# A change to a kernel

A Trainium2 kernel in raw Bass. Each change is traced through the code before it is run; then its result is given, and at the end why.

## The inputs

From the reference program:

~~~python
D_MODEL = 1024
BATCH = 1
SEQ = 256
DEPTH = 1
HEAD_DIM = 64
BLOCK = 128
DIL_PATTERNS = ((128, 1), (512, 4), (2048, 16))
N_DIL_GROUPS = 3
DIL_HEADS_PER_GROUP = 8
DIL_HEADS = N_DIL_GROUPS * DIL_HEADS_PER_GROUP
DIL_WIDTH = DIL_HEADS * HEAD_DIM
DIL_MERGED = DIL_HEADS_PER_GROUP * HEAD_DIM
SWA_WINDOW = 128
SWA_Q_HEADS = 16
SWA_KV_HEADS = 2
SWA_Q_WIDTH = SWA_Q_HEADS * HEAD_DIM
SWA_KV_WIDTH = SWA_KV_HEADS * HEAD_DIM
IN_WIDTHS = (DIL_WIDTH, DIL_WIDTH, DIL_WIDTH, SWA_Q_WIDTH, SWA_KV_WIDTH, SWA_KV_WIDTH, D_MODEL, D_MODEL)
IN_WIDTH = sum(IN_WIDTHS)
MOE_GROUPS = 4
EXPERTS_PER_GROUP = 8
N_EXPERTS = MOE_GROUPS * EXPERTS_PER_GROUP
TOP_K = 2
D_EXPERT = 512
RMS_EPS = 1e-6
DEPTH_2 = 2
N_EVEN = (DEPTH_2 + 1) // 2
N_ODD = DEPTH_2 // 2
POOL_DIM = D_MODEL // 2
POOL_WINDOWS = (2, 4, 8, 16)
N_POOL_GROUPS = len(POOL_WINDOWS)
POOL_GROUP_DIM = POOL_DIM // N_POOL_GROUPS
MLA_HEADS = 8
QK_NOPE_DIM = 64
QK_ROPE_DIM = 32
QK_DIM = QK_NOPE_DIM + QK_ROPE_DIM
def setup_inputs(seed=0):
    out = dict(first_inputs(seed))
    for name, value in second_inputs(seed + 1).items():
        if name != "x":
            out[name + "_2"] = value
    return out
def setup_inputs(seed=0):
    import zlib
    import numpy as np
    out = dict(_drawn_inputs(seed))
    spreads = {}
    factors = {'b_group': 5.099,
     'b_router': 3.162,
     'ev_norm_2': 4.15,
     'ev_pool_scale_2': 4.615,
     'ev_q_norm_2': 8.0,
     'ev_kv_norm_2': 8.0,
     'od_norm_2': 6.097,
     'od_b_rgate_2': 8.0,
     'od_b_igate_2': 8.0,
     'xa_norm_x_2': 8.0,
     'xa_norm_mem_2': 8.0,
     'ffn_norm_2': 3.079,
     'final_norm_2': 2.782}
    for name, (base, spread) in spreads.items():
        noise = np.random.default_rng([zlib.crc32(name.encode()), seed]).standard_normal(out[name].shape)
        drawn = base * np.exp(spread * noise) if base else spread * noise
        out[name] = __import__('jax').numpy.asarray(drawn.astype(out[name].dtype))
    for name, factor in factors.items():
        out[name] = (out[name] * factor).astype(out[name].dtype)
    return out
~~~

## The kernel

This version passes the check below. Parts that the changes do not touch are left out, as marked.

~~~python
# ... lines 1 to 4 stand in the diff
F32 = mybir.dt.float32
F32R = mybir.dt.float32r
I32 = mybir.dt.int32
ALU = mybir.AluOpType
ACT = mybir.ActivationFunctionType
AX = mybir.AxisListType
P = 128
T = 256
D = 1024
DC = D // P
HD = 64
GROUPS = ((128, 1), (512, 4), (2048, 16))
DIL_HEADS = 8
# ... lines 18 to 23 left out
SLOTS = 64
TWICE = (PAIRS_OUT - 1) // P
# ... lines 26 to 31 left out
MLA_H, NOPE, ROPE, QK = 8, 64, 32, 96
XA_H, XA_HD = 4, 256
# ... lines 34 to 37 left out
HL = 3
UNIT = 2048
# ... lines 40 to 47 left out
def shape_constants():
# ... lines 49 to 56 left out
    first = np.concatenate([*pats, np.eye(P),
                            np.broadcast_to(np.arange(N_GRP, 0, -1), (P, N_GRP)),
                            np.broadcast_to(np.arange(N_EXP, 0, -1), (P, N_EXP))], 1).astype(np.float32)
# ... lines 60 to 72 left out
    second = np.concatenate([causal, swap, put.reshape(P, -1), freq,
# ... lines 74 to 80 left out
def build(nc, t, out):
    with ExitStack() as ctx:
        def sb(name, shape, dt=F32):
            return ctx.enter_context(nc.sbuf_tensor(name, shape, dt))
        def sem(name):
            return ctx.enter_context(nc.semaphore(name))
# ... lines 87 to 91 left out
        whi = [sb(f"whi{i}", [P, UNIT], F32R) for i in range(HL)]
        wlo = [sb(f"wlo{i}", [P, UNIT], F32R) for i in range(HL)]
        xh = sb("xh", [P, DC, T], F32R)
        xl = sb("xl", [P, DC, T], F32R)
# ... lines 96 to 105 left out
        ps = ctx.enter_context(nc.psum_tensor("ps", [P, 8, 512], F32))
        pat = c1[:, 0:1024].rearrange("p (g k) -> p g k", g=4)
        ident = c1[:, 1024:1152]
# ... lines 109 to 128 left out
        qs = chunks(36 * T, 8)
        ks, vs = chunks(44 * T, 1), area(45 * T, 2, P)
        sg = chunks(46 * T, 16)
        lg, logits = area(54 * T, 2, 36), area(55 * T, T)
        route = area(50 * T, PAIRS_OUT + P + N_EXP + 1)
        row_no, before = route[:, 0:PAIRS_OUT], route[:, PAIRS_OUT:PAIRS_OUT + P]
# ... lines 135 to 152 left out
        both = area(58 * T + 960, SLOTS)
# ... lines 154 to 187 left out
        raw_landed = [sem(f"raw_landed{i}") for i in range(RAW)]
        hi_ready, lo_ready, unit_used = sem("hi_ready"), sem("lo_ready"), sem("unit_used")
        lin_evac = [sem("lin_evac0"), sem("lin_evac1")]
        x_landed = [sem(f"x_landed{b}") for b in range(4)]
        consts_landed, second_landed = sem("consts_landed"), sem("second_landed")
        vec_landed, out_landed, x_again = sem("vec_landed"), sem("out_landed"), sem("x_again")
        ones_set = sem("ones_set")
        first_landed = [sem(f"first_landed{q}") for q in range(4)]
        first_hi, first_lo = sem("first_hi"), sem("first_lo")
        sq_ready, ss_ready, ms_ready, rstd_ready = sem("sq_ready"), sem("ss_ready"), sem("ms_ready"), sem("rstd_ready")
        h_ready, xh_ready, xl_ready = sem("h_ready"), sem("xh_ready"), sem("xl_ready")
        dve_step = sem("dve_step")
        silu_done, hid_ready, ah_ready, al_ready = (sem("silu_done"), sem("hid_ready"),
                                                                sem("ah_ready"), sem("al_ready"))
        att_scored, att_biased, att_max, att_exp, att_probs = (sem("att_scored"), sem("att_biased"), sem("att_max"),
                                                               sem("att_exp"), sem("att_probs"))
        att_turned, att_pt, att_mixed, att_out = sem("att_turned"), sem("att_pt"), sem("att_mixed"), sem("att_out")
        def sems(names):
            return [sem(n) for n in names.split()]
        route_grp, route_grp_exp, route_two, route_two_exp = sems("route_grp route_grp_exp route_two route_two_exp")
        ranks_go, ranks_mm, logits_turned, route_landed, moe_starts = sems(
            "ranks_go ranks_mm logits_turned route_landed moe_starts")
# ... lines 210 to 213 left out
        store_go = sem("store_go")
        r_silu, r_hid, r_hid_mm, r_hid_h, r_hid_l, r_y, y_stored, y_scaled, y_summed, y_turned = sems(
            "r_silu r_hid r_hid_mm r_hid_h r_hid_l r_y y_stored y_scaled y_summed y_turned")
        y_landed = [sem(f"y_landed{a}") for a in range(4)]
        x_summed, sums_there = sem("x_summed"), sem("sums_there")
# ... lines 219 to 229 left out
        pool_step = sem("pool_step")
        mem_again = sem("mem_again")
        lam_abs, lam_exp, lam_scale, lru_half, lru_r, lru_i, lru_x, lru_a, lru_kept, lru_t, lru_t_max, lru_root = sems(
            "lam_abs lam_exp lam_scale lru_half lru_r lru_i lru_x lru_a lru_kept lru_t lru_t_max lru_root")
        result = sem("result")
        units = []
        def kview(w):
            return w.rearrange("(k p) n -> p k n", p=P)
        def cut(w, kc, step, n=None):
# ... lines 239 to 245 left out
        u_in = cut(t["w_in"][0], DC, 256)
# ... lines 247 to 291 left out
        for w in ("od_w_rgate_2", "od_w_igate_2"):
            units.append((t[w][0].rearrange("h (k p) n -> p (h k) n", p=P), DC, 256))
# ... lines 294 to 297 left out
        trio0 = [0, ffn[0][1]]
        def wview(buf, u, kc, n):
            return buf[u % HL][:, 0:kc * n].rearrange("p (k n) -> p k n", k=kc)
# ... lines 301 to 308 stand in the diff
        def attention(kind, l=0):
# ... lines 310 to 318 stand in the diff
                            c = 4 * g + hh // 2
                            sc.append([(qd[lo:lo + HD, c, qt * P:qt * P + P], kd[lo:lo + HD, c, 0:nk])])
                            bi.append((g, float(sl[8 * g + hh]) * 8.0))
# ... lines 322 to 328 stand in the diff
                for c in range(8):
                    for qt in range(2):
                        nk = P * (qt + 1)
                        sc, bi, pv = [], [], []
                        for i in range(2):
                            h = 2 * c + i
                            kv = h // 8
                            kk = ks[:, 0, :] if kv == i else kswap[:, 0, :]
                            sc.append([(qs[HD * i:HD * i + HD, c, qt * P:qt * P + P], kk[HD * i:HD * i + HD, 0:nk])])
# ... lines 338 to 344 stand in the diff
                        nk = P * (qt + 1)
                        sc, pv = [], []
                        for i in range(2):
                            h = 2 * c + i
# ... lines 349 to 355 stand in the diff
                        sc = [[(xq[:, 2 * h + k, qt * P:qt * P + P], xk[:, 2 * h + k, :]) for k in range(2)]]
# ... lines 357 to 363 stand in the diff
        mem_sq, x_sq = chunks(8 * T, 8), chunks(24 * T, 8)
        ev_h = over("ev_h", 8 * T, [P, DC, T], F32R)
        ev_l = over("ev_l", 16 * T, [P, DC, T], F32R)
        first_rstd = area(42 * T, T)
        cosr, sinr, turns, spare = area(43 * T, T), area(44 * T, T), area(41 * T, T), area(42 * T, T)
# ... lines 369 to 371 left out
        mq, my = chunks(54 * T, 8), chunks(29 * T, 4)
        xq, xk = chunks(8 * T, 8), chunks(0, 8)
        xv = area(16 * T, 2, 1024)
        lgate, lxb, lxc = chunks(8 * T, 8), area(16 * T, 8, T + 4), chunks(25 * T, 8)
        lr, li, lrc = chunks(33 * T, 8), chunks(41 * T, 8), chunks(54 * T, 8)
# ... lines 377 to 383 stand in the diff
        lat, kv_scaled, kv_rstd, q_rstd = hbuf[:, 3:6, :], hbuf[:, 6:7, :], hbuf[:, 7, :], scr[:, 2048:2304]
        sil = [scr[:, 0:512], scr[:, 512:1024]]
        hid = [scr[:, 1024:1536], scr[:, 1536:2048]]
        lc_h, lc_l = over("lc_h", 41 * T, [P, 4, T], F32R), over("lc_l", 45 * T, [P, 4, T], F32R)
        og_h, og_l = over("og_h", 54 * T, [P, DC, T], F32R), over("og_l", 25 * T, [P, DC, T], F32R)
        def lru_in(part, h, k):
            return part[:, 2 * (h % 2) + k, :]
# ... lines 391 to 395 left out
        def _(sp):
# ... lines 397 to 399 left out
            def load(u, src, i=None, step=6):
# ... lines 401 to 404 left out
                kc, n = src.shape[1], src.shape[2]
# ... lines 406 to 412 left out
            def load_gated(p0, n, g, uu, d):
# ... lines 414 to 426 left out
                    load(p0 + 3 * n - 1, d(n // 2 - 1, 1))
                else:
# ... lines 429 to 435 stand in the diff
            def rows_of(m):
                return P if m < HEAVY else SLOTS if m < FEW else SLOTS // 2
# ... lines 438 to 511 left out
                sp.wait_ge(result, b + 1)
                sp.dma_start(out.rearrange("(c p) t -> p c t", p=P)[:, 2 * b:2 * b + 2, :],
                             hbuf[:, 2 * b:2 * b + 2, :]).then_inc(out_landed, 16)
            sp.wait_ge(out_landed, 64)
        @block.tensor
        def _(pe):
            st = dict(lin=0, sq=0, step=0, xl=0, y=0, fresh=False)
            def high_in(u, i=None, step=6):
                pe.wait_ge(hi_ready, (0 if i is None else i * step) + u + 1)
            def low_in(u, i=None, step=6):
                pe.wait_ge(lo_ready, (0 if i is None else i * step) + u + 1)
            def weights_in(u, i=None, step=6):
                high_in(u, i, step)
                low_in(u, i, step)
            def high_first(o, blocks, u, i=None):
                fresh, st["fresh"] = st["fresh"], False
                high_in(u, i)
                for b, parts in enumerate(blocks):
                    for a, (wh, wl, h, l) in enumerate(parts):
# ... lines 531 to 541 left out
            def triple(o, parts, first=True, last=True, group=True):
                fresh, st["fresh"] = st["fresh"], False
                mm = None
                for a, (wh, wl, h, l) in enumerate(parts):
                    if fresh and a % 2 == 0:
                        split_in()
                    mm = nc.tensor.matmul(o, wh, h, start=first and a == 0, stop=False, skip_group_check=not group)
                    nc.tensor.matmul(o, wh, l, start=False, stop=False, skip_group_check=not group)
                    mm = nc.tensor.matmul(o, wl, h, start=False, stop=last and a == len(parts) - 1,
                                          skip_group_check=not group)
                return mm
            def lin_bank():
                m = st["lin"]
                st["lin"] += 1
                if m >= 2:
                    pe.wait_ge(lin_evac[m % 2], m // 2)
                return ps[:, 6 + m % 2, :].rearrange("p (c t) -> p c t", c=2)
            def feature_unit(u, hsrc=None, lsrc=None, half=None, bank=None):
                hsrc, lsrc = hsrc or xh, lsrc or xl
                _, kc, n = units[u]
                if half != 1:
                    if bank is None:
                        st["bank"] = lin_bank()
                    else:
                        st["bank"] = ps[:, bank, :].rearrange("p (c t) -> p c t", c=2)
                o = st["bank"]
                wh, wl = wview(whi, u, kc, n), wview(wlo, u, kc, n)
                if half is None:
                    widths = [min(P, n - at) for at in range(0, n, P)]
                    blocks = [[(wh[:, k, b * P:b * P + w], wl[:, k, b * P:b * P + w], hsrc[:, k, :], lsrc[:, k, :])
                               for k in range(kc)] for b, w in enumerate(widths)]
                    high_first([o[0:w, b, :] for b, w in enumerate(widths)], blocks, u).then_inc(unit_used, 1)
                    return
                if half == 0:
                    weights_in(u)
                w = min(P, n - half * P)
                mm = triple(o[0:w, half, :], [(wh[:, k, half * P:half * P + w], wl[:, k, half * P:half * P + w],
# ... lines 579 to 584 stand in the diff
                    st["bank"] = lin_bank()
                    high_in(u)
                o = st["bank"]
                wh, wl = wview(whi, u, kc, n), wview(wlo, u, kc, n)
                fresh, st["fresh"] = st["fresh"], False
                both = [(tt, k) for tt in range(2) for k in range(kc)]
                steps = [(p, tt, k) for p in range(2) for tt, k in both]
                if part is not None:
                    steps = steps[part * len(steps) // parts:(part + 1) * len(steps) // parts]
# ... lines 594 to 608 left out
            def squares(k, c, at=0, bank=5, both=False, col=0):
                st["sq"] += 1
                pe.wait_ge(sq_ready, st["sq"])
# ... lines 612 to 625 left out
            def opening(o, u, h, l, both=False, bank=5):
                kc, n = (units[u][1], units[u][2]) if units[u] else (DC, T)
                weights_in(u)
                wh, wl = wview(whi, u, kc, n), wview(wlo, u, kc, n)
# ... lines 630 to 655 left out
            def split_in():
                st["xl"] += 1
                pe.wait_ge(xl_ready, st["xl"])
            def all_out():
                for b in range(2):
                    pe.wait_ge(lin_evac[b], (st["lin"] + 1 - b) // 2)
            def score(s, step):
                if s >= 1:
                    pe.wait_ge(att_biased, s)
                for g, pairs in enumerate(step["scores"]):
                    o = score_bank(step, g)
# ... lines 667 to 672 stand in the diff
                    pe.wait_ge(att_pt, s)
                b = 0
                for g in range(len(step["scores"])):
                    for kt in range(step["nk"] // P):
                        mm = nc.tensor.transpose(ps[:, 2 + b // 4, (b % 4) * P:(b % 4) * P + P],
                                                 S[s % 3][:, g, kt * P:kt * P + P], ident)
                        b += 1
                mm.then_inc(att_turned, 1)
            def mix(s, step, PT):
                y = st["y"]
                pe.wait_ge(att_pt, s + 1)
                if y >= 2:
                    pe.wait_ge(att_out, y - 1)
                per = step["nk"] // P
# ... lines 687 to 709 stand in the diff
            def gated(p0, n, trio):
                def gu(u, j, jj, i=None):
                    for w, bank in ((u, 4 + (2 * j) % 4), (u + 1, 5 + (2 * j) % 4)):
# ... lines 713 to 717 left out
                        wh, wl = wview(whi, w, DC, T), wview(wlo, w, DC, T)
# ... lines 719 to 722 left out
                def down(u, j, jj, i=None, first=False, last=False):
                    high_in(u, i)
                    pe.wait_ge(al_ready, jj)
                    wh, wl = wview(whi, u, 2, D), wview(wlo, u, 2, D)
# ... lines 727 to 757 left out
            def experts(p0):
# ... lines 759 to 767 left out
                def unit(u, m, up, part, i=None):
                    add = 0 if i is None else i * LOOP
                    high_in(u, i, 6 * LOOP)
                    wh, wl = wview(whi, u, 4, 512), wview(wlo, u, 4, 512)
                    four = slice(4 * part, 4 * part + 4)
                    rows = {}
                    for s in passes(m):
# ... lines 775 to 785 left out
                        for k in range(4):
                            nc.tensor.matmul(o, h[:, k, :], wh[:, k, :], start=part == 0 and k == 0, stop=False)
# ... lines 788 to 790 left out
                    for s in passes(m):
                        for k in range(4):
                            mm = nc.tensor.matmul(ps[:, s % 2 + 2 * up, :], rows[s][0][:, k, :], wl[:, k, :], start=False,
                                                  stop=part == 1 and k == 3)
# ... lines 795 to 800 stand in the diff
                    if m >= HEAVY:
                        pe.wait_ge(pair_out, add + m - HEAVY + 1)
                        pe.wait_ge(r_hid, add + first)
# ... lines 804 to 810 stand in the diff
                    if first >= 1:
                        pe.wait_ge(r_hid_l, add + first)
                    if 1 <= m <= TWICE:
                        pe.wait_ge(r_y, first)
# ... lines 815 to 821 stand in the diff
                    first, last = passes(m)[0], passes(m)[-1]
                    wh, wl = wview(whi, u, 2, D), wview(wlo, u, 2, D)
                    w = P if m < HEAVY else SLOTS
                    def rows_by(src, weights, start=False, stop=False):
                        for s in passes(m):
                            for n in range(2):
                                o, cols = ps[0:w, 4 + 2 * (s - first) + n, :], slice(512 * n, 512 * n + 512)
                                for k in range(2):
                                    mm = nc.tensor.matmul(o, src[s % 2][:, 2 * half + k, 0:w], weights[:, k, cols],
# ... lines 831 to 838 left out
                    if half == 1:
                        rows_by(hid_l, wh)
                        low_in(u, i, 6 * LOOP)
                        rows_by(hid_h, wl, stop=True).then_inc(unit_used, 1)
# ... lines 843 to 858 left out
                pe.wait_ge(xh_ready, st["xl"])
                for c in range(4):
                    gather(c, False)
                pe.wait_ge(xl_ready, st["xl"])
# ... lines 863 to 890 left out
            wh, wl = wview(whi, 0, DC, 256), wview(wlo, 0, DC, 256)
# ... lines 892 to 919 left out
            wh, wl = wview(whi, u, DC, 256), wview(wlo, u, DC, 256)
            triple(o[:, 0, :], [(wh[:, k, 0:P], wl[:, k, 0:P], xh[:, k, :], xl[:, k, :]) for k in range(DC)])
            for tt in range(2):
                for k in range(DC):
# ... lines 924 to 927 left out
                    mm = nc.tensor.matmul(oo, h, wl[:, k, P:256], start=False, stop=k == DC - 1)
# ... lines 929 to 931 left out
            nc.tensor.matmul(ps[0:HD, 5, 0:T], ident[:, HD:P], ks[:, 0, :], start=True, stop=True)
            nc.tensor.matmul(ps[HD:P, 5, 0:T], ident[:, 0:HD], ks[:, 0, :], start=True,
# ... lines 934 to 941 stand in the diff
                feature_unit(u, ah, al)
                if u == u_br[0]:
                    st["fresh"] = True
                feature_unit(u + 1)
            st["fresh"] = True
            residual(u_out)
            opening(lin_bank(), u_router, xb_h, xb_l)
# ... lines 949 to 1016 left out
            wh, wl = wview(whi, u_qup, 2, 768), wview(wlo, u_qup, 2, 768)
# ... lines 1018 to 1038 left out
            wh, wl = wview(whi, u_kvup, 1, 1024), wview(wlo, u_kvup, 1, 1024)
# ... lines 1040 to 1055 left out
            wh, wl = wview(whi, u_pool, 4, P), wview(wlo, u_pool, 4, P)
# ... lines 1057 to 1088 left out
            for a in range(2):
                u = u_rg + a
                weights_in(u)
                wh, wl = wview(whi, u, DC, 256), wview(wlo, u, DC, 256)
# ... lines 1093 to 1114 left out
        def _(act):
            st = dict(hi=0, lin=0, step=0, split=0, want=0, norm=0, sums=0, top=moe)
            def hi(u, i=None, step=6):
# ... lines 1118 to 1122 left out
                nc.scalar.activation(whi[u % HL][:, 0:n], raw[u % RAW][:, 0:n], ACT.Copy).then_inc(hi_ready, 1)
# ... lines 1124 to 1176 left out
            def stage(us, tokens=None):
                for a, u in enumerate(us):
                    ahead(u)
                    m = st["lin"]
                    if tokens and m % 2 == 0:
                        act.wait_ge(col_there, 1)
                        act.wait_ge(unit_used, u + 1)
                        for tt in range(2):
                            last = nc.scalar.activation(tokens(a)[:, tt, :], ps[:, 6, tt * T:(tt + 1) * T], ACT.Copy,
                                                        scale=rcol[:, tt:tt + 1])
                        last.then_inc(lin_evac[0], 1)
                    st["lin"] += 1
            def exps(s, step):
                act.wait_ge(att_max, s + 1)
                b, nk = s % 3, step["nk"]
# ... lines 1192 to 1197 left out
                if step["merged"]:
                    last = nc.scalar.activation(S[b][:, 0:n, 0:nk], S[b][:, 0:n, 0:nk], ACT.Exp,
                                                bias=sm[:, b, 3:4], scale=step["scale"], accum_out=sm[:, b, 6:7])
                else:
                    for g in range(n):
                        last = nc.scalar.activation(S[b][:, g, 0:nk], S[b][:, g, 0:nk], ACT.Exp,
                                                    bias=sm[:, b, 3 + g:4 + g], scale=step["scale"],
                                                    accum_out=sm[:, b, 6 + g:7 + g])
# ... lines 1206 to 1218 stand in the diff
                base = st["step"]
                exps(base, steps[0])
                for a, step in enumerate(steps):
                    if a + 1 < len(steps):
                        exps(base + a + 1, steps[a + 1])
                    copy_turned(base + a, step, PT)
# ... lines 1225 to 1227 left out
            def experts(p0):
# ... lines 1229 to 1244 left out
                def up_out(u, s, i=None):
                    act.wait_ge(unit_used, (0 if i is None else i * (6 * LOOP)) + u)
                    nc.scalar.activation(hid[s % 2], ps[:, 2 + s % 2, :], ACT.Copy).then_inc(pair_out, 1)
# ... lines 1248 to 1357 left out
            def y_scale(tt):
                act.wait_ge(y_landed[2 * tt], 16)
                first = y_back[:, 2 * tt, :]
                nc.scalar.activation(first, first, ACT.Copy, scale=gates[:, tt, 0:1]).then_inc(y_scaled, 1)
            def gated(p0, n, trio):
# ... lines 1363 to 1365 left out
                def high(j, ready, used=None, i=None):
# ... lines 1367 to 1369 left out
                    nc.scalar.activation(ah[:, 2 * (j % 2):2 * (j % 2) + 2, :],
                                         hid[j % 2].rearrange("p (c t) -> p c t", c=2), ACT.Copy).then_inc(ah_ready, 1)
# ... lines 1372 to 1375 left out
                if trio == 0:
                    act.wait_ge(lam_abs, 1)
                    nc.scalar.activation(lsm[:, 1, :], lsm[:, 0, :], ACT.Exp, scale=-1.0).then_inc(lam_exp, 1)
# ... lines 1379 to 1413 left out
            stage(u_in[0:12])
            stage(u_in[12:18], lambda a: vd[:, :, a * 256:(a + 1) * 256])
            stage(u_in[18:23])
            def gates_out(a):
# ... lines 1418 to 1424 stand in the diff
                    st["lin"] += 1
            attend(steps_a, PT_first, gates_out)
            split_highs(qs, u_in[-1] + 1)
            for k, u in enumerate(u_br):
                for half in range(2):
                    act.wait_ge(sg_scaled, 2 * k + half + 1)
                    two = sg[:, 8 * half + 2 * k:8 * half + 2 * k + 2, :]
                    nc.scalar.activation(two, two, ACT.Sigmoid).then_inc(gates_there, 1)
# ... lines 1433 to 1482 left out
            for b in range(2):
                last = nc.scalar.activation(hbuf[:, 4 * b:4 * b + 4, :], x[:, 4 * b:4 * b + 4, :], ACT.Square,
                                            scale=1.0 / 32)
# ... lines 1486 to 1515 left out
            nc.scalar.activation(cosr[0:QK, :], cosr[0:QK, :], ACT.Sin).then_inc(trig, 1)
# ... lines 1517 to 1528 left out
            for half in range(2):
                m = st["lin"] + half
                for b in range(2):
                    last = nc.scalar.activation(ypool[:, 2 * half + b, :],
                                                ps[:, 6 + m % 2, b * T:b * T + T], ACT.Identity,
                                                scale=vcol("pool_scale", 2 * half + b))
# ... lines 1535 to 1563 left out
            for a in range(4):
                stage(u_od[a:a + 1])
                if a in (2, 3):
                    two = slice(2 * a - 4, 2 * a - 2)
# ... lines 1568 to 1618 left out
        def _(dve):
# ... lines 1620 to 1652 left out
            def square(src, a, b):
                sq = v.tensor_tensor(hbuf[:, a:b, :], src[:, a:b, :], src[:, a:b, :], ALU.mult)
                if b - a == 2:
                    link(sq)
                    sq = v.tensor_tensor(hbuf[:, a, :], hbuf[:, a, :], hbuf[:, a + 1, :], ALU.add)
                sq.then_inc(sq_ready, 1)
            def norm(src, c, width, gain, dst=None, squared=False, done=None, at=0, bank=5, between=None,
# ... lines 1660 to 1666 left out
                to = hbuf if dst is None else dst
# ... lines 1668 to 1679 left out
            def root(width, to, bank=5, col=0):
# ... lines 1681 to 1683 left out
                v.reciprocal(to, to).then_inc(ms_ready, 1)
# ... lines 1685 to 1716 left out
            def all_out():
                for b in range(2):
                    dve.wait_ge(lin_evac[b], (st["lin"] + 1 - b) // 2)
            def add_sums(ready, gain=None):
                for b in range(4):
                    ready(b)
                    two = x[:, 2 * b:2 * b + 2, :]
# ... lines 1724 to 1746 left out
            def bias_max(s, step):
                dve.wait_ge(att_scored, s + 1)
                if s >= 3:
                    dve.wait_ge(att_turned, s - 2)
                b, nk, n = s % 3, step["nk"], len(step["scores"])
# ... lines 1752 to 1764 left out
                last.then_inc(att_biased, 1)
                dve.wait_ge(att_biased, s + 1)
# ... lines 1767 to 1772 left out
                    link(v.scalar_tensor_tensor(out=sm[:, b, 0:n], in0=sm[:, b, 0:n], scalar=step["scale"],
                                                in1=sink_row[:, step["sink"]:step["sink"] + n],
                                                op0=ALU.mult, op1=ALU.max))
                    v.tensor_scalar(sm[:, b, 3:3 + n], sm[:, b, 0:n], -1.0, None, ALU.mult).then_inc(att_max, 1)
                else:
                    v.tensor_scalar(sm[:, b, 3:3 + n], sm[:, b, 0:n], -step["scale"], None,
                                    ALU.mult).then_inc(att_max, 1)
            def probs(s, step):
                dve.wait_ge(att_exp, s + 1)
                b, nk, n = s % 3, step["nk"], len(step["scores"])
# ... lines 1783 to 1788 left out
                else:
                    for g in range(n):
# ... lines 1791 to 1794 left out
                        else:
                            last = v.tensor_scalar(S[b][:, g, 0:nk], S[b][:, g, 0:nk], sm[:, b, 9 + g:10 + g], None,
                                                   ALU.mult)
                last.then_inc(att_probs, 1)
            def attend(steps, y_of, between=None):
                base = st["step"]
                def out(a):
                    step = steps[a]
# ... lines 1803 to 1810 stand in the diff
                bias_max(base, steps[0])
                bias_max(base + 1, steps[1])
                for a, step in enumerate(steps):
                    probs(base + a, step)
                    if a >= 2:
                        out(a - 2)
                    if a + 2 < len(steps):
                        bias_max(base + a + 2, steps[a + 2])
# ... lines 1819 to 1822 left out
                dve.wait_ge(att_out, st["y"])
                st["step"] += len(steps)
            def experts(p0):
# ... lines 1826 to 1836 left out
                def hidden(s):
                    dve.wait_ge(r_silu, s + 1)
                    v.tensor_tensor(hid[s % 2], ps[:, 2 + s % 2, :], sil[s % 2], ALU.mult).then_inc(r_hid, 1)
# ... lines 1840 to 2050 left out
            dve.wait_ge(unit_used, u_in[22] + 1)
# ... lines 2052 to 2059 left out
            def gates_ahead(a):
                if a == 21:
                    dve.wait_ge(att_out, 4)
# ... lines 2063 to 2073 left out
            for k, u in enumerate(u_br):
                two = slice(2 * k, 2 * k + 2)
# ... lines 2076 to 2082 left out
                v.tensor_tensor(hbuf[:, two, :], bank(m), sd, ALU.mult).then_inc(lin_evac[m % 2], 1)
# ... lines 2084 to 2089 left out
                v.tensor_tensor(hbuf[:, two, :], hbuf[:, two, :], ss, ALU.add).then_inc(h_ready, 1)
# ... lines 2091 to 2101 left out
            def wide(a, n):
# ... lines 2103 to 2124 left out
            v.tensor_tensor(col(4, 4), gl, wide(0, 4), ALU.subtract).then_inc(route_grp, 1)
# ... lines 2126 to 2160 left out
            two = row[:, 0:2 * TWICE].rearrange("p (j b) -> p j b", b=2)
# ... lines 2162 to 2166 left out
            v.tensor_tensor(both, ident[:, 0:SLOTS], ident[:, SLOTS:], ALU.add).then_inc(both_set, 1)
# ... lines 2168 to 2191 left out
            def fold(to, done):
                link(v.tensor_tensor(to[:, 0:4, :], to[:, 0:4, :], to[:, 4:8, :], ALU.add))
                link(v.tensor_tensor(to[:, 0:2, :], to[:, 0:2, :], to[:, 2:4, :], ALU.add))
                v.tensor_tensor(to[:, 0, :], to[:, 0, :], to[:, 1, :], ALU.add).then_inc(done, 1)
# ... lines 2196 to 2211 left out
            for b in range(4):
                dve.wait_ge(y_turned, b + 1)
                two = x[:, 2 * b:2 * b + 2, :]
                v.tensor_tensor(two, ps[:, b, :].rearrange("p (c t) -> p c t", c=2), two, ALU.add).then_inc(x_summed, 1)
# ... lines 2216 to 2276 left out
            v.tensor_tensor(kr[0:QK, :], kr[0:QK, :], hbuf[0:QK, 0, :], ALU.add).then_inc(kr_turned, 1)
# ... lines 2278 to 2287 left out
            v.tensor_tensor(mq[0:QK, :, :], mq[0:QK, :, :], hbuf[0:QK, :, :], ALU.add).then_inc(mq_turned, 1)
# ... lines 2289 to 2308 left out
            for src, at in ((ypool, 0), (my, 4)):
                for k in (0, 2):
                    to = slice(at + k, at + k + 2)
# ... lines 2312 to 2392 left out
        def _(pool):
            pool.wait_ge(att_mixed, len(steps_a))
# ... lines 2395 to 2449 left out
            g.tensor_copy(mk[NOPE:QK, :, :], kr[NOPE:QK, :].unsqueeze(1).broadcast_to([ROPE, MLA_H, T])).then_inc(
                mk_rope_there, 1)
            pool.wait_ge(att_mixed, len(steps_a) + len(steps_m) + len(steps_x[0]))
# ... lines 2453 to 2490 left out
~~~

## The check

Each version is built for the chip and then run in the instruction-level simulator with its race detector on. The run must end, and the outputs must be finite and agree with the reference within bounds. A version can fail by a data race, a semaphore race, a deadlock, NaN or inf, wrong values, a read of memory that it has not written, or a refusal by the build. The simulator fills memory that was never written with NaN and refuses most reads of bytes that still belong to an earlier tile.

## Change 1, to the kernel above

~~~diff
--- before.py
+++ after.py
@@ -1,4 +1,5 @@
 from contextlib import ExitStack
+from itertools import product
 import numpy as np
 import concourse.bass as bass
 from concourse import mybir
@@ -301,8 +302,25 @@
         def usize(u):
             return units[u][1] * units[u][2] if units[u] else UNIT
         def score_bank(step, g):
+            if "head" in step:
+                bank, at = 0 if step["head"] == 0 else 5, g * T
+                if step["nk"] == P:
+                    bank, at = step["head"], g * P
+                elif g == 2:
+                    bank, at = 1, step["head"] * T
+                return ps[:, bank, at:at + step["nk"]]
             at = g * T if len(step["scores"]) == 3 else g * 512
             return ps[:, at // 512, at % 512:at % 512 + step["nk"]]
+        def mixed_bank(step, y):
+            if step["half_bank"]:
+                return ps[:, 4, y % 2 * T:y % 2 * T + T]
+            return ps[:, 4 + y % 2, :]
+        def turned_in(PT, s, step):
+            return PT[s % 4 if "head" in step else s % 2]
+        def turned_free(s, step):
+            if "head" in step:
+                return s - 3
+            return s - 3 if s in (2 * DIL_HEADS, 2 * DIL_HEADS + 1) else s - 1
         def gather_bank(c, low):
             return c if low else 4 + c % 4
         compact = nc.dram_tensor("compact_y", (WIDE, D), F32, kind="Internal").ap()
@@ -310,9 +328,8 @@
             steps = []
             if kind == "dil":
                 sl = slopes(24)
-                for hh in range(DIL_HEADS):
-                    lo = HD * (hh % 2)
-                    for qt in range(2):
+                for pair, qt, head in product(range(DIL_HEADS // 2), range(2), range(2)):
+                        hh, lo = 2 * pair + head, HD * head
                         nk = P * (qt + 1)
                         sc, bi, pv = [], [], []
                         for g in range(3):
@@ -322,7 +339,7 @@
                             for kt in range(qt + 1):
                                 pv.append((vd[:, kt, (8 * g + hh) * HD:(8 * g + hh + 1) * HD], g, kt))
                         steps.append(dict(nk=nk, qt=qt, scores=sc, bias=bi, merged=True, sink=None, scale=0.125,
-                                          pv=[(lo, 0, pv)], last=hh % 2 == 1 and qt == 1,
+                                          head=head, half_bank=True, pv=[(lo, 0, pv)], last=hh % 2 == 1 and qt == 1,
                                           y=[qd[:, hh // 2, :]]))
             elif kind == "swa":
                 sl = slopes(SWA_HEADS)
@@ -338,7 +355,7 @@
                             bi.append((3, float(sl[h]) * 8.0))
                             pv.append((HD * i, 0, [(vs[:, kt, kv * HD:(kv + 1) * HD], i, kt) for kt in range(qt + 1)]))
                         steps.append(dict(nk=nk, qt=qt, scores=sc, bias=bi, merged=False, sink=2 * c, scale=0.125,
-                                          pv=pv, last=qt == 1, y=[qs[:, c, :]]))
+                                          half_bank=True, pv=pv, last=qt == 1, y=[qs[:, c, :]]))
             elif kind == "mla":
                 for c in range(4):
                     for qt in range(2):
@@ -349,7 +366,7 @@
                             sc.append([(mq[0:QK, h, qt * P:qt * P + P], mk[0:QK, h, 0:nk])])
                             pv.append((HD * i, 0, [(mv[:, kt, h * HD:(h + 1) * HD], i, kt) for kt in range(qt + 1)]))
                         steps.append(dict(nk=nk, qt=qt, scores=sc, bias="causal", merged=False, sink=None,
-                                          scale=float(QK) ** -0.5, pv=pv, last=qt == 1, y=[my[:, c, :]]))
+                                          half_bank=False, scale=float(QK) ** -0.5, pv=pv, last=qt == 1, y=[my[:, c, :]]))
             else:
                 for h in range(XA_H):
                     for qt in range(2):
@@ -357,7 +374,7 @@
                         pv = [(0, k, [(xv[:, kt, (2 * h + k) * P:(2 * h + k + 1) * P], 0, kt) for kt in range(2)])
                               for k in range(2)]
                         steps.append(dict(nk=T, qt=qt, scores=sc, bias=None, merged=False, sink=None,
-                                          scale=float(XA_HD) ** -0.5, pv=pv, last=qt == 1, by_key=l == 0,
+                                          half_bank=False, scale=float(XA_HD) ** -0.5, pv=pv, last=qt == 1, by_key=l == 0,
                                           y=[xq[:, 2 * h, :], xq[:, 2 * h + 1, :]]))
             return steps
         kr = area(24 * T, T)
@@ -377,7 +394,8 @@
         reset, keep, lsm = area(49 * T, T), area(51 * T, T), area(50 * T, 10, 8)
         kswap = x[:, 6:7, :]
         S = [scr[:, b * 768:(b + 1) * 768].rearrange("p (g k) -> p g k", g=3) for b in range(3)]
-        PT_first = [x[:, 3 * b:3 * b + 3, :].rearrange("p c (b q) -> p (c b) q", q=P) for b in range(2)]
+        PT_first = [v.rearrange("p c (b q) -> p (c b) q", q=P)
+                    for v in (x[:, 0:3, :], x[:, 3:6, :], sg[:, 8:11, :], sg[:, 11:14, :])]
         PT_mla = [area((33 + 2 * b) * T, 4, P) for b in range(2)]
         PT_later = [area((54 + 2 * b) * T, 4, P) for b in range(2)]
         hbuf = scr[:, 0:2048].rearrange("p (c t) -> p c t", c=8)
@@ -429,7 +447,7 @@
                     load(p0 + 3 * n - 1, d(n // 2, 0))
             wg = t["w_e_gate"][0].rearrange("e (h p k) n -> h e p k n", p=P, h=2)
             wu = t["w_e_up"][0].rearrange("e (h p k) n -> h e p k n", p=P, h=2)
-            wdn = t["w_e_down"][0].rearrange("e (h k p) n -> h e p k n", p=P, h=2)
+            wdn = t["w_e_down"][0].rearrange("e (h p k) n -> h e p k n", p=P, h=2)
             def row_start(m, i=None):
                 at = start_i[0:1, m:m + 1] if i is None else start_i[0:1, bass.ds(i * LOOP + m, 1)]
                 return sp.value_load(at, min_val=0, max_val=PAIRS_OUT)
@@ -579,6 +597,18 @@
                                                hsrc[:, k, :], lsrc[:, k, :]) for k in range(kc)])
                 if half == 1:
                     mm.then_inc(unit_used, 1)
+            def fourth_unit(u, part):
+                _, kc, n = units[u]
+                if part == 0:
+                    st["bank"] = lin_bank()
+                    weights_in(u)
+                b, ks = part // 2, range(part % 2 * kc // 2, (part % 2 + 1) * kc // 2)
+                wh, wl = wview(whi, u, kc, n), wview(wlo, u, kc, n)
+                mm = triple(st["bank"][:, b, :], [(wh[:, k, b * P:b * P + P], wl[:, k, b * P:b * P + P], xh[:, k, :],
+                                                   xl[:, k, :]) for k in ks],
+                            first=part % 2 == 0, last=part % 2 == 1)
+                if part == 3:
+                    mm.then_inc(unit_used, 1)
             def token_unit(u, part=None, parts=1):
                 _, kc, n = units[u]
                 if not part:
@@ -667,6 +697,34 @@
                     for a, (q, k) in enumerate(pairs):
                         mm = nc.tensor.matmul(o, q, k, start=a == 0, stop=a == len(pairs) - 1)
                 mm.then_inc(att_scored, 1)
+            def score_two(s, first, second):
+                if s >= 1:
+                    pe.wait_ge(att_biased, s)
+                turns = ((0, 0), (1, 2), (0, 1), (1, 0), (0, 2), (1, 1))
+                for n, (a, g) in enumerate(turns):
+                    step = (first, second)[a]
+                    q, k = step["scores"][g][0]
+                    mm = nc.tensor.matmul(score_bank(step, g), q, k, start=True, stop=True)
+                    if n >= 4:
+                        mm.then_inc(att_scored, 1)
+            def mix_two(s, first, second, PT):
+                y = st["y"]
+                pe.wait_ge(att_pt, s + 2)
+                if y >= 2:
+                    pe.wait_ge(att_out, y - 1)
+                at, per = first["qt"] * P, first["nk"] // P
+                n = len(first["pv"][0][2])
+                for a in range(n):
+                    for b, step in enumerate((first, second)):
+                        lo, _, pv = step["pv"][0]
+                        v, g, kt = pv[a]
+                        mm = nc.tensor.matmul(mixed_bank(step, y)[lo:lo + HD, at:at + P], v,
+                                              turned_in(PT, s + b, step)[:, g * per + kt, :], start=a == 0,
+                                              stop=a == n - 1)
+                        if a == n - 1:
+                            mm.then_inc(att_mixed, 1)
+                if second["last"]:
+                    st["y"] += 1
             def turn(s, step):
                 pe.wait_ge(att_probs, s + 1)
                 if s >= 1:
@@ -687,23 +745,36 @@
                 for lo, k, pv in step["pv"]:
                     for a, (v, g, kt) in enumerate(pv):
                         w = v.shape[1]
-                        mm = nc.tensor.matmul(ps[lo:lo + w, 4 + y % 2, k * T + step["qt"] * P:k * T + step["qt"] * P + P],
-                                              v, PT[s % 2][:, g * per + kt, :], start=a == 0, stop=a == len(pv) - 1)
+                        at = k * T + step["qt"] * P
+                        mm = nc.tensor.matmul(mixed_bank(step, y)[lo:lo + w, at:at + P], v,
+                                              turned_in(PT, s, step)[:, g * per + kt, :], start=a == 0,
+                                              stop=a == len(pv) - 1)
                 mm.then_inc(att_mixed, 1)
                 if step["last"]:
                     st["y"] += 1
             def attend(steps, PT, between=None):
                 base = st["step"]
-                score(base, steps[0])
-                score(base + 1, steps[1])
+                def two(a):
+                    return a < len(steps) and "head" in steps[a]
+                if two(0):
+                    score_two(base, steps[0], steps[1])
+                else:
+                    score(base, steps[0])
+                    score(base + 1, steps[1])
                 for a, step in enumerate(steps):
                     s = base + a
                     if between:
                         between(a)
-                    if a + 2 < len(steps):
+                    if two(a + 2):
+                        if a % 2 == 0:
+                            score_two(s + 2, steps[a + 2], steps[a + 3])
+                    elif a + 2 < len(steps):
                         score(s + 2, steps[a + 2])
                     turn(s, step)
-                    if a >= 1:
+                    if a >= 1 and two(a - 1):
+                        if a % 2 == 0:
+                            mix_two(s - 2, steps[a - 2], steps[a - 1], PT)
+                    elif a >= 1:
                         mix(s - 1, steps[a - 1], PT)
                 mix(base + len(steps) - 1, steps[-1], PT)
                 st["step"] += len(steps)
@@ -795,6 +866,8 @@
                         if m < TWICE and up and part and s % 2 == 0:
                             mm.then_inc(first_done, 1)
                     mm.then_inc(unit_used, 1)
+                def features(src, k):
+                    return src.rearrange("s (h p k) -> s h k p", h=2, k=2)[:, k // 2, k % 2, :]
                 def turn_hidden(m, i=None):
                     add = 0 if i is None else i * LOOP
                     first = passes(m)[0]
@@ -804,7 +877,7 @@
                         for at, src in ((0, sil), (256, hid)):
                             for k in range(4):
                                 mm = nc.tensor.matmul(ps[:, 6, at + k * SLOTS:at + (k + 1) * SLOTS],
-                                                      src[first % 2][:, k * P:k * P + P], both, start=True, stop=True)
+                                                      features(src[first % 2], k), both, start=True, stop=True)
                         mm.then_inc(r_hid_mm, 1)
                         return
                     pe.wait_ge(r_hid, add + passes(m)[-1] + 1)
@@ -815,7 +888,7 @@
                     for s in passes(m):
                         for k in range(4):
                             mm = nc.tensor.transpose(ps[:, 6 + s - first, k * P:k * P + P],
-                                                     hid[s % 2][:, k * P:k * P + P], ident)
+                                                     features(hid[s % 2], k), ident)
                         mm.then_inc(r_hid_mm, 1)
                 def down(half, u, m, i=None):
                     add = 0 if i is None else i * LOOP
@@ -934,8 +1007,7 @@
                              stop=True).then_inc(kswap_mm, 1)
             pe.wait_ge(kswap_there, 1)
             def gates_between(a):
-                if a % 2 == 0:
-                    feature_unit(u_in[23 + a // 4], half=a % 4 // 2)
+                fourth_unit(u_in[23 + a // 4], a % 4)
             attend(steps_a, PT_first, gates_between)
             split_in()
             for u in u_br:
@@ -1206,13 +1278,14 @@
                 last.then_inc(att_exp, 1)
             def copy_turned(s, step, PT):
                 act.wait_ge(att_turned, s + 1)
-                if s >= 2:
-                    act.wait_ge(att_mixed, s - 1)
+                if turned_free(s, step) > 0:
+                    act.wait_ge(att_mixed, turned_free(s, step))
+                to = turned_in(PT, s, step)
                 n = len(step["scores"]) * step["nk"] // P
-                last = nc.scalar.activation(PT[s % 2][:, 0:min(n, 4), :],
+                last = nc.scalar.activation(to[:, 0:min(n, 4), :],
                                             ps[:, 2, 0:min(n, 4) * P].rearrange("p (b q) -> p b q", q=P), ACT.Copy)
                 if n > 4:
-                    last = nc.scalar.activation(PT[s % 2][:, 4:n, :],
+                    last = nc.scalar.activation(to[:, 4:n, :],
                                                 ps[:, 3, 0:(n - 4) * P].rearrange("p (b q) -> p b q", q=P), ACT.Copy)
                 last.then_inc(att_pt, 1)
             def attend(steps, PT, between=None):
@@ -1418,7 +1491,7 @@
                 k = a // 4
                 if a == 21:
                     split_high(qd[:, 0:4, :], ah[:])
-                if a % 4 == 2:
+                if a % 4 == 3:
                     u = u_in[23 + k]
                     ahead(u)
                     evac(u, st["lin"], sg[:, 2 * k:2 * k + 2, :])
@@ -1803,8 +1876,9 @@
                     if step["last"]:
                         dve.wait_ge(att_mixed, base + a + 1)
                         w = len(step["y"])
-                        v.tensor_copy(y_of(st["yk"], w), ps[:, 4 + st["y"] % 2, 0:w * T].rearrange("p (c t) -> p c t",
-                                                                                    c=w)).then_inc(att_out, 1)
+                        v.tensor_copy(y_of(st["yk"], w),
+                                      mixed_bank(step, st["y"])[:, 0:w * T].rearrange("p (c t) -> p c t",
+                                                                                      c=w)).then_inc(att_out, 1)
                         st["y"] += 1
                         st["yk"] += w
                 st["yk"] = 0
~~~

### Trace

1. Hunks in order.
   - Import of `product`.
   - `score_bank`: dil steps carry `head`. At nk=256, head 0 uses bank 0 (g 0, 1), head 1 uses bank 5, and g 2 uses bank 1. At nk=128, bank = head.
   - `mixed_bank`: dil and swa use the two halves of bank 4; mla and xa keep banks 4/5.
   - `turned_in`/`turned_free`: four PT slots for dil, two otherwise.
   - Dil order becomes pair, qt, head; swa, mla and xa gain `half_bank`.
   - `PT_first` gains `sg[:, 8:11]` and `sg[:, 11:14]`.
   - `wdn` becomes `(h p k)`.
   - `fourth_unit` is new.
   - `score_two` and `mix_two` are new; `mix` and PE `attend` change.
   - `features` is used in `turn_hidden`.
   - `gates_between`, ACT `copy_turned`, ACT gate evacuation at `a % 4 == 3`, DVE `out`.

2. How long is `steps_a`? Dil gives 4·2·2 = 16 steps. The gates use `u_in[23 + a // 4]`, the ACT side names a=21, and `turned_free` singles out s=16 and 17, so the 16 swa steps follow: 32 in all. At a=16, `two(15)` holds and a is even, so `mix_two(14, ...)` runs. At a=17, `two(16)` is false and `mix(16)` runs. At a=14 and 15 the `elif` scores 16 and 17. The closing `mix` handles step 31. Every step is mixed once and `att_mixed` counts in step order.

3. Scores. The order of `turns` at nk=256 is banks 0,1,0,5,1,5. Heads use row halves 0-63 and 64-127, so two row tiles must not write one bank together. Neighbours always differ in bank. Bank 1 is written by (1,2) and by (0,2), but (0,1), on the same rows as (0,2), stands between them. At nk=128 the heads have banks 0 and 1. The first `att_scored` comes from (0,2), when head 0 is complete; the matmul still due, (1,1), writes bank 5 or bank 1 while head 0 is read from banks 0/1 (nk=256) or bank 0 (nk=128). No clash. The next `score_two(s)` waits `att_biased >= s`, covering both heads. Bank 5 was last used by kswap, closed by `pe.wait_ge(kswap_there, 1)`. The lines in `bias_max` that read scores are left out.

4. PT slots. Step 4 takes slot 0 after `att_mixed >= 1` (step 0); step 15 takes slot 3 after 12 (step 11). Step 16 takes slot 0, last read by step 12: needs 13, and s−3=13. Step 17 needs 14 and has 14. Step 18 needs 17, and s−1=17. All exact.

5. Does the gate evacuation overwrite slots 2 and 3 early? `sg[:, 8:10]` is written for k=4 at a=19, after `unit_used` from PE iteration 19. The last PT read there is step 14, mixed on PE at a=16. MATMULs complete in program order, so the write is later. Other early tenants of 54T to 60T cannot be listed from the printed lines.

6. Progress. PE a=0: scores 2 and 3 wait `att_biased` 2, provided by the first two `bias_max`. PE a=2: scores 4 and 5 wait 4; `bias_max(3)` sits in DVE a=1 and waits `att_turned` 1. `mix_two(0)` waits `att_pt` 2, both copies free of any mix wait. Copy 4 waits `att_mixed` 1, given at PE a=2. At a=16 `mix_two(14)` waits `att_pt` 16, whose copies need at most 12. No cycle.

7. Gates. `fourth_unit` parts 0,1 accumulate block 0 with k 0-3 and 4-7, parts 2,3 block 1. `start` of block 1 clears bits of a finished block only. Part 3 increments `unit_used`; ACT evacuates at a=4k+3, and `lin_bank` waits for the unit two earlier. The DVE `gates_ahead` lines are left out.

8. Expert layout. New weight row = 256h + 2p + k. `features` splits the 512 columns by the same `(h p k)` and takes `[:, k // 2, k % 2, :]`; `down` pairs `2 * half + k` with `weights[:, k, cols]`. Both the transpose and the `both` path use it. The sum over features is only permuted. The operand is fp32 with a step of 2 elements, 128 wide, a plain free-dimension step.

9. `mix_two` interleaves two accumulation groups in bank 4. Head 0 writes partitions 0-63, head 1 64-127. The Trainium skill's PSUM page puts the zero region at bank × written quadrants, so neither start clears the other's bits. Different column tiles may write one bank together.

10. Now both values of y share bank 4. Is the DVE read of one y ordered before the PE write of the next? The only direct wait is `if y >= 2: pe.wait_ge(att_out, y - 1)`, which frees y−2, the same half, and not y−1. Dil first: y=0 ends with step 3, read by `out(3)` in DVE a=5. The first write of y=1 is `mix_two(4)` at PE a=6, behind `turn(6)`, which waits `att_probs` 7. `probs(6)` is in DVE a=6, behind `out(3)` on a strict FIFO engine. The same holds for y=2 and y=3. Dil is ordered through `att_probs`.

11. Swa mixes one iteration after its turn, not two. Take step 15, the last of y=3. `out(15)` runs in DVE a=17, and that iteration reads `probs(17)`, then `out(15)`. PE a=17 does `turn(17)`, waiting `att_probs` 18, which `probs(17)` gives before the copy. Then comes `mix(16)` with y=4: `att_pt` 17, already required by `turn(17)`, and `att_out` 3, which covers y=0..2. Nothing before `mix(16)` waits for `att_out` 4. So PE writes `ps[:, 4, 0:256]` columns, partitions 0-63 and then 64-127, while DVE may read `ps[:, 4, 256:512]` on all 128 partitions.

12. Does another wait close it? `fourth_unit` waits for weights and `lin_evac`, and precedes `turn`. `score(19)` waits `att_biased` 19, from `bias_max(18)` in DVE a=16. Both come earlier than `out(15)`. The pattern repeats: `mix(18)` (y=5) beside `out(17)` (y=4), and so on to y=11. Bytes differ, yet bank and quadrants are equal; the Trainium skill's PSUM page says TensorE write and VectorE read collide there even at disjoint columns. Before the change, 4 + y % 2 gave separate banks.

13. Mla after swa: DVE closes with `dve.wait_ge(att_out, st["y"])`, so its first score is handled by a drained DVE and its first bank 4 write is ordered.

14. Weighing: index maps, slots and semaphore counts close. The one open place is bank 4 from step 16 on, an unordered PE write against a DVE read in one bank. The columns are disjoint and four transposes delay the PE, so it depends on the detector judging by bank. Forecast: a data race, as a PSUM bank conflict in swa attention.

Verdict before the run: it fails with a data race (chance of passing: 42 in 100).

### Result

The version failed with a data race.

~~~text
PsumBankConflict: PSUM bank conflict (core 0): PE WRITE(ps) and the earlier PE WRITE(ps) both use PSUM bank 1, partitions 0-31, and nothing orders them: the earlier instruction is PE instruction #1156 and engine PE is only synchronized with PE instructions through #1142. PSUM collision: two Tensor Engine matmuls from different row tiles (stationary operands at SBUF partitions 64 and 0, tiling mode 64x128) write the same PSUM bank quadrant (partitions 0-127 and 0-127) without ordering. The PE array runs different row tiles of one tiling mode concurrently; on trn2 this is NRT error 1004 (PSUM_COLLISION) at 4 or more fp32 columns per matmul and silently wrong sums at 1-2 columns.
Prior Instruction I-2884 :  PE Matmult out=[dt.float32@ps_set+768:[[4096, 128], [1, 256]]] in=[dt.float32@arena_set+1020928:[[15872, 64], [1, 256]], dt.float32@arena_set+1017984:[[15872, 64], [1, 128]]] start_tensor_calc=True stop_tensor_calc=True tile_size=(64, 128) tile_position=(64, 0) 
Current Instruction I-2887 :  PE Matmult out=[dt.float32@ps_set+512:[[4096, 128], [1, 256]]] in=[dt.float32@arena_set+5120:[[15872, 64], [1, 256]], dt.float32@arena_set+2176:[[15872, 64], [1, 128]]] start_tensor_calc=True stop_tensor_calc=True tile_size=(64, 128) tile_position=(0, 0)  update:S[att_scored]++1
~~~

## Trying a fix

Two row tiles share bank 1. At nk=256, `score_bank` puts g 2 of head 1 at `ps` column 768 and of head 0 at 512. `turns` issues I-2884 (1,2), rows 64, then I-2887 (0,2), rows 0; the latter carries the `att_scored` update. (0,1) between them is no wait: PE stays synchronized only through #1142. Sharing bank 1, set off by the new `elif g == 2`, needs a completion wait. Six 256-column blocks fill three banks, so (1,2) can signal `att_scored` and (0,2) can wait for it; `bias_max` of head 0 must then count both increments. Moving (1,2) last would put its write beside the DVE read of bank 1. Step 11 adds the unordered bank 4 access: swa `mix` must await `att_out` y.

~~~diff
--- before.py
+++ after.py
@@ -705,6 +705,8 @@
                     step = (first, second)[a]
                     q, k = step["scores"][g][0]
+                    if n == 4:
+                        pe.wait_ge(att_scored, s + 1)
                     mm = nc.tensor.matmul(score_bank(step, g), q, k, start=True, stop=True)
-                    if n >= 4:
+                    if n in (1, 5):
                         mm.then_inc(att_scored, 1)
             def mix_two(s, first, second, PT):
@@ -740,6 +742,7 @@
                 y = st["y"]
                 pe.wait_ge(att_pt, s + 1)
-                if y >= 2:
-                    pe.wait_ge(att_out, y - 1)
+                free = y if step["half_bank"] else y - 1
+                if free >= 1:
+                    pe.wait_ge(att_out, free)
                 per = step["nk"] // P
                 for lo, k, pv in step["pv"]:
@@ -1819,5 +1822,5 @@
                 dve.wait_ge(rstd_ready, st["norm"])
             def bias_max(s, step):
-                dve.wait_ge(att_scored, s + 1)
+                dve.wait_ge(att_scored, s + (2 if step.get("head") == 0 else 1))
                 if s >= 3:
                     dve.wait_ge(att_turned, s - 2)
~~~

The wait at `n == 4` orders (0,2) after (1,2), and DVE reads only after the last matmul of the pair. Each pair still adds two to `att_scored`, and the second increment follows the PE wait. For swa, `out(15)` needs only `att_mixed` 16, given before `mix(16)` waits for `att_out` 4, so no cycle arises. The risk left lies in unprinted lines: another user of `att_scored`, or an earlier tenant of the new PT slots. Chance of passing: 80 in 100.

The patched version passed the check.

The pass confirms that the `att_scored` wait orders the bank 1 writes; the patched version was not run on a chip. That part cures the fault. It gives up the early start of `bias_max` for head 0, which now also awaits (1,1). The try's "Moving (1,2) last would put its write beside the DVE read" holds only if head 0 is signalled earlier; counting both increments prevents it. The swa wait on `att_out` was not tested alone, so no run shows that it was needed.

## Why change 1 failed

The deciding rule stands in the message: two matmuls from different row tiles of one tiling mode must not write the same PSUM bank quadrant without ordering. Before the change each head had its own `score` call. One call of a dil step stays on one row half, and the next waits `pe.wait_ge(att_biased, s)`.

Chip harm is unclear. The message gives error 1004 for colliding row tiles, but the Trainium skill's TensorE page has MATMULs start and end in program order, and (1, 0), on the same rows as (1, 2), lies between the two writes. Whether they overlap at that spacing was not run.

The trace in hindsight. The trace forecast a data race, but from another place than the reported one; the reported pair was in its hands in step 3.

Step 3 is false where it lets an intervening matmul order the two writes: "(0,1), on the same rows as (0,2), stands between them" is so, but it is no wait.

Step 14 is false: "The one open place is bank 4". Bank 1 was open too, and was reported first.

The bank 4 suspicion of steps 11 and 12 follows from the printed waits, but no run shows it: the first run stopped at bank 1, and the patched version already holds the stronger `att_out` wait.

Steps 3 and 7 left unprinted DVE lines open.

To carry over. When a change interleaves matmuls from different row tiles of one tiling mode, list for each PSUM bank quadrant every pair of their writes and name the completion wait, direct or through another engine, or the explicit drain that orders them; an intervening matmul is neither.
